# PSUM bank handover between the gate transpose and the result spread in the expert pass loop of a MoE encoder layer

A Trainium2 kernel in raw Bass, reviewed for correctness before it was run.

## The reference

~~~python
import jax, jax.numpy as jnp
from jax import lax
import numpy as np
D_MODEL = 1024
BATCH = 1
SEQ = 256
DEPTH = 1
HEAD_DIM = 64
N_HEADS_A = 8
N_KV_HEADS_A = 2
N_HEADS_B = 8
MIX_WIDTH = (N_HEADS_A + N_HEADS_B) * HEAD_DIM
DILATED_BRANCHES = ((128, 1), (512, 4), (2048, 16))
Q_BLOCK = 128
GRID_W = 64
ROPE_THETA = 10000.0
N_EXPERTS = 32
TOP_K = 4
D_FF = D_MODEL
SWIGLU_LIMIT = 7.0
SWIGLU_ALPHA = 1.702
EXPERT_BLOCK = 128
EPS = 1e-6
SPLIT_SIZES = (N_HEADS_A * HEAD_DIM, N_KV_HEADS_A * HEAD_DIM, N_KV_HEADS_A * HEAD_DIM,
               N_HEADS_B * HEAD_DIM, N_HEADS_B * HEAD_DIM, N_HEADS_B * HEAD_DIM)
IN_WIDTH = sum(SPLIT_SIZES)
SPLIT_POINTS = tuple(int(v) for v in np.cumsum(SPLIT_SIZES)[:-1])
kernel_name = "hymba_grid_dilated_moe_encoder"
def rms_norm(x, g):
    x32 = x.astype(jnp.float32)
    y = x32 * lax.rsqrt(jnp.mean(x32 * x32, axis=-1, keepdims=True) + EPS)
    return (y * g.astype(jnp.float32)).astype(x.dtype)
def rope_angles(pos, dim):
    inv = ROPE_THETA ** (-jnp.arange(0, dim, 2, dtype=jnp.float32) / dim)
    return pos.astype(jnp.float32)[:, None] * inv[None, :]
def apply_rope(x, ang):
    c = jnp.cos(ang)[None, :, None, :].astype(x.dtype)
    s = jnp.sin(ang)[None, :, None, :].astype(x.dtype)
    x1, x2 = jnp.split(x, 2, axis=-1)
    return jnp.concatenate([x1 * c - x2 * s, x2 * c + x1 * s], axis=-1)
def axial_rope(x, ang_row, ang_col):
    half = HEAD_DIM // 2
    return jnp.concatenate([apply_rope(x[..., :half], ang_row),
                            apply_rope(x[..., half:], ang_col)], axis=-1)
def grid_attention(q, k, v):
    B, S = q.shape[:2]
    G = N_HEADS_A // N_KV_HEADS_A
    nq = S // Q_BLOCK
    scale = HEAD_DIM ** -0.5
    qb = q.reshape(B, nq, Q_BLOCK, N_KV_HEADS_A, G, HEAD_DIM).transpose(1, 0, 2, 3, 4, 5)
    def block(qi):
        s = jnp.einsum('bqhgd,bkhd->bhgqk', qi, k).astype(jnp.float32) * scale
        p = jax.nn.softmax(s, axis=-1).astype(v.dtype)
        return jnp.einsum('bhgqk,bkhd->bqhgd', p, v)
    o = lax.map(block, qb)
    return o.transpose(1, 0, 2, 3, 4, 5).reshape(B, S, N_HEADS_A * HEAD_DIM)
def dilated_attention(q, k, v):
    B, S, H, _ = q.shape
    nq = S // Q_BLOCK
    scale = HEAD_DIM ** -0.5
    def block(i):
        start = i * Q_BLOCK
        qi = lax.dynamic_slice_in_dim(q, start, Q_BLOCK, axis=1)
        t = start + jnp.arange(Q_BLOCK)
        outs, lses = [], []
        for window, dil in DILATED_BRANCHES:
            r = window // (2 * dil)
            idx = t[:, None] + dil * jnp.arange(-r, r + 1)[None, :]
            valid = (idx >= 0) & (idx < S)
            idxc = jnp.clip(idx, 0, S - 1)
            kg = jnp.take(k, idxc, axis=1)
            vg = jnp.take(v, idxc, axis=1)
            s = jnp.einsum('bqhd,bqjhd->bhqj', qi, kg).astype(jnp.float32) * scale
            s = jnp.where(valid[None, None], s, -1e30)
            lse = jax.nn.logsumexp(s, axis=-1, keepdims=True)
            p = jnp.exp(s - lse).astype(v.dtype)
            outs.append(jnp.einsum('bhqj,bqjhd->bqhd', p, vg))
            lses.append(lse[..., 0])
        w = jax.nn.softmax(jnp.stack(lses, axis=0), axis=0)
        w = w.transpose(0, 1, 3, 2)[..., None].astype(v.dtype)
        return jnp.sum(jnp.stack(outs, axis=0) * w, axis=0)
    o = lax.map(block, jnp.arange(nq))
    return o.transpose(1, 0, 2, 3, 4).reshape(B, S, H * HEAD_DIM)
def moe_ffn(h, w_router, b_router, w_gate, b_gate, w_up, b_up, w_down, b_down):
    N, D = h.shape
    logits = (h @ w_router + b_router).astype(jnp.float32)
    top_vals, top_idx = lax.top_k(logits, TOP_K)
    gates = jax.nn.softmax(top_vals, axis=-1)
    NK = N * TOP_K
    e_flat = top_idx.reshape(NK)
    tok_flat = jnp.arange(NK) // TOP_K
    g_flat = gates.reshape(NK)
    order = jnp.argsort(e_flat)
    e_sorted, tok_sorted, g_sorted = e_flat[order], tok_flat[order], g_flat[order]
    counts = jax.ops.segment_sum(jnp.ones((NK,), jnp.int32), e_flat, num_segments=N_EXPERTS)
    starts = jnp.cumsum(counts) - counts
    pad_counts = (counts + EXPERT_BLOCK - 1) // EXPERT_BLOCK * EXPERT_BLOCK
    pad_ends = jnp.cumsum(pad_counts)
    pad_starts = pad_ends - pad_counts
    dest = pad_starts[e_sorted] + (jnp.arange(NK) - starts[e_sorted])
    NB = (NK + EXPERT_BLOCK - 1) // EXPERT_BLOCK + N_EXPERTS
    rows = NB * EXPERT_BLOCK
    row_tok = jnp.zeros((rows,), jnp.int32).at[dest].set(tok_sorted)
    row_w = jnp.zeros((rows,), jnp.float32).at[dest].set(g_sorted)
    block_e = jnp.clip(jnp.searchsorted(pad_ends, jnp.arange(NB) * EXPERT_BLOCK, side='right'),
                       0, N_EXPERTS - 1)
    def expert_block(args):
        e, toks, wts = args
        xb = h[toks]
        g = xb @ w_gate[e] + b_gate[e]
        u = xb @ w_up[e] + b_up[e]
        g = jnp.minimum(g, SWIGLU_LIMIT)
        u = jnp.clip(u, -SWIGLU_LIMIT, SWIGLU_LIMIT)
        act = (u + 1.0) * (g * jax.nn.sigmoid(SWIGLU_ALPHA * g))
        return (act @ w_down[e] + b_down[e]) * wts[:, None].astype(h.dtype)
    ys = lax.map(expert_block, (block_e, row_tok.reshape(NB, EXPERT_BLOCK),
                                row_w.reshape(NB, EXPERT_BLOCK)))
    return jax.ops.segment_sum(ys.reshape(rows, D), row_tok, num_segments=N)
def setup_inputs(seed: int = 0) -> dict:
    key = jax.random.key(seed)
    ks = jax.random.split(key, 20)
    f32 = jnp.float32
    nrm = lambda k, shape, s: jax.random.normal(k, shape, f32) * s
    gain = lambda k, shape: 1.0 + 0.1 * jax.random.normal(k, shape, f32)
    L, E = DEPTH, N_EXPERTS
    return {
        "x": jax.random.normal(ks[0], (BATCH, SEQ, D_MODEL), f32),
        "attn_norm": gain(ks[1], (L, D_MODEL)),
        "w_in": nrm(ks[2], (L, D_MODEL, IN_WIDTH), D_MODEL ** -0.5),
        "q_norm": gain(ks[3], (L, HEAD_DIM)),
        "k_norm": gain(ks[4], (L, HEAD_DIM)),
        "out_norm_a": gain(ks[5], (L, N_HEADS_A * HEAD_DIM)),
        "out_norm_b": gain(ks[6], (L, N_HEADS_B * HEAD_DIM)),
        "w_out": nrm(ks[7], (L, MIX_WIDTH, D_MODEL), MIX_WIDTH ** -0.5),
        "ffn_norm": gain(ks[8], (L, D_MODEL)),
        "w_router": nrm(ks[9], (L, D_MODEL, E), D_MODEL ** -0.5),
        "b_router": nrm(ks[10], (L, E), 0.01),
        "w_gate": nrm(ks[11], (L, E, D_MODEL, D_FF), D_MODEL ** -0.5),
        "b_gate": nrm(ks[12], (L, E, D_FF), 0.01),
        "w_up": nrm(ks[13], (L, E, D_MODEL, D_FF), D_MODEL ** -0.5),
        "b_up": nrm(ks[14], (L, E, D_FF), 0.01),
        "w_down": nrm(ks[15], (L, E, D_FF, D_MODEL), D_FF ** -0.5),
        "b_down": nrm(ks[16], (L, E, D_MODEL), 0.01),
        "final_norm": gain(ks[17], (D_MODEL,)),
    }
def reference(x, attn_norm, w_in, q_norm, k_norm, out_norm_a, out_norm_b, w_out,
              ffn_norm, w_router, b_router, w_gate, b_gate, w_up, b_up, w_down, b_down,
              final_norm):
    B, S, D = x.shape
    ROWS = S // GRID_W
    pos = jnp.arange(S)
    row = jnp.repeat(jnp.arange(ROWS), GRID_W)
    col = jnp.tile(jnp.arange(GRID_W), ROWS)
    ang_row = rope_angles(row, HEAD_DIM // 2)
    ang_col = rope_angles(col, HEAD_DIM // 2)
    ang_1d = rope_angles(pos, HEAD_DIM)
    for l in range(DEPTH):
        hn = rms_norm(x, attn_norm[l])
        proj = hn @ w_in[l]
        qa, ka, va, qb, kb, vb = jnp.split(proj, SPLIT_POINTS, axis=-1)
        qa = qa.reshape(B, S, N_HEADS_A, HEAD_DIM)
        ka = ka.reshape(B, S, N_KV_HEADS_A, HEAD_DIM)
        va = va.reshape(B, S, N_KV_HEADS_A, HEAD_DIM)
        qa = axial_rope(rms_norm(qa, q_norm[l]), ang_row, ang_col)
        ka = axial_rope(rms_norm(ka, k_norm[l]), ang_row, ang_col)
        oa = grid_attention(qa, ka, va)
        qb = apply_rope(qb.reshape(B, S, N_HEADS_B, HEAD_DIM), ang_1d)
        kb = apply_rope(kb.reshape(B, S, N_HEADS_B, HEAD_DIM), ang_1d)
        vb = vb.reshape(B, S, N_HEADS_B, HEAD_DIM)
        ob = dilated_attention(qb, kb, vb)
        mix = jnp.concatenate([rms_norm(oa, out_norm_a[l]), rms_norm(ob, out_norm_b[l])], axis=-1)
        x = x + mix @ w_out[l]
        hf = rms_norm(x, ffn_norm[l]).reshape(B * S, D)
        y = moe_ffn(hf, w_router[l], b_router[l], w_gate[l], b_gate[l],
                    w_up[l], b_up[l], w_down[l], b_down[l])
        x = x + y.reshape(B, S, D).astype(x.dtype)
    return rms_norm(x, final_norm)
_drawn_inputs = setup_inputs
def setup_inputs(seed=0):
    import zlib
    import numpy as np
    out = dict(_drawn_inputs(seed))
    spreads = {}
    factors = {'b_gate': 8.0, 'b_up': 24.16, 'b_down': 8.0}
    for name, (base, spread) in spreads.items():
        noise = np.random.default_rng([zlib.crc32(name.encode()), seed]).standard_normal(out[name].shape)
        drawn = base * np.exp(spread * noise) if base else spread * noise
        out[name] = __import__('jax').numpy.asarray(drawn.astype(out[name].dtype))
    for name, factor in factors.items():
        out[name] = (out[name] * factor).astype(out[name].dtype)
    return out
~~~

## The kernel before

This version deadlocked:

~~~text
DeadlockException: Deadlock detected!
simulate(): machine quiescent with 44 timeline(s) still parked — deadlock:
  core 0 I-1320: parked on DeviceAcquire { device: Engine { engine: PE, component: WAIT_STAGE }, role: OTHER, parts: DeviceParts { mask: 65535, mode: 0 } }
  core 0 I-1320: parked on SemWait { wait: SyncWait { sync_type: semaphore, id: 227, ant_name: Some("added3"), wait_mode: sem_ge_reg, wait_value: None, wait_reg: Some("PE_tmp_1275") }, receive_overhead_ns: 29 }
  core 0 I-1321: parked on DeviceAcquire { device: Engine { engine: PE, component: WAIT_STAGE }, role: OTHER, parts: DeviceParts { mask: 65535, mode: 0 } }
  core 0 I-1322: parked on DeviceAcquire { device: Engine { engine: PE, component: WAIT_STAGE }, role: OTHER, parts: DeviceParts { mask: 65535, mode: 0 } }
  core 0 I-1323: parked on DeviceAcquire { device: Engine { engine: PE, component: WAIT_STAGE }, role: OTHER, parts: DeviceParts { mask: 65535, mode: 0 } }
  core 0 I-1325: parked on DeviceAcquire { device: Engine { engine: PE, component: WAIT_STAGE }, role: OTHER, parts: DeviceParts { mask: 65535, mode: 0 } }
  core 0 I-1326: parked on DeviceAcquire { device: Engine { engine: PE, component: WAIT_STAGE }, role: OTHER, parts: DeviceParts { mask: 65535, mode: 0 } }
  core 0 I-1327: parked on DeviceAcquire { device: Engine { engine: PE, component: WAIT_STAGE }, role: OTHER, parts: DeviceParts { mask: 65535, mode: 0 } }
[cut]
~~~

Parts that the change does not touch are left out, as marked.

~~~python
from contextlib import ExitStack
import concourse.bass as bass
import numpy as np
from concourse import mybir
ALU = mybir.AluOpType
ACT = mybir.ActivationFunctionType
AX = mybir.AxisListType
F32 = mybir.dt.float32
I32 = mybir.dt.int32
P = 128
SEQ = 256
D = 1024
TC = SEQ // P
KC = D // P
HD = 64
HEADS_A, KV_A, HEADS_B = 8, 2, 8
HEADS = HEADS_A + HEADS_B
GROUP_A = HEADS_A // KV_A
BRANCHES = ((128, 1), (512, 4), (2048, 16))
GRID_W = 64
THETA = 10000.0
E = 32
TOP_K = 4
F = 1024
FC = F // P
LIMIT = 7.0
ALPHA = 1.702
EPS = 1e-6
SCALE = HD ** -0.5
SLOTS = 64
MAX_PASSES = E + SEQ * TOP_K // SLOTS - 1
TABLE = MAX_PASSES + 1
UNITS = 12
UNIT = 2 * F
NOT_ROUTED = -16384.0
C_ID = 0
C_TRI = C_ID + P
C_TRI_IN = C_TRI + P
C_ONE = C_TRI_IN + E
C_IOTA = C_ONE + P
C_COSA = C_IOTA + 2 * SLOTS
C_SINA = C_COSA + TC * HD
C_COSB = C_SINA + TC * HD
C_SINB = C_COSB + TC * HD
C_LOGM = C_SINB + TC * HD
C_END = C_LOGM + TC * SEQ
PROJ = (
# ... lines 48 to 53 left out
PROJ_UNITS = 9
PROJ_BANK = (4, 5, 6, 7, 0, 1, 5, 6, 7, 0)
S_BANK = (3, 4, 1)
PT_BANK = (5, 6)
O_BANK = (7, 0)
OP_BANK = (5, 6, 7, 0)
SP_BANK = (7, 6, 3, 4)
R_MAX = 3
R_SEL = 14
R_NPASS = 20
R_WT = 22
R_PICK = 28
R_PSUM = 31
# ... lines 67 to 92 left out
def encoder_kernel(nc, x, attn_norm, w_in, q_norm, k_norm, out_norm_a, out_norm_b, w_out,
                   ffn_norm, w_router, b_router, w_gate, b_gate, w_up, b_up, w_down, b_down,
                   final_norm, consts, out):
    with ExitStack() as ctx:
        def sb(name, shape, dt=F32):
            return ctx.enter_context(nc.sbuf_tensor(name, shape, dt))
        def sem(name):
            return ctx.enter_context(nc.semaphore(name))
# ... lines 101 to 168 left out
        GT = temp(512 * 11, SEQ)
        S = temp(512 * 12, TC * SLOTS).rearrange("p (c s) -> p c s", s=SLOTS)
        G = temp(512 * 13, TC * 2 * SLOTS).rearrange("p (c s) -> p c s", s=2 * SLOTS)
# ... lines 172 to 174 left out
        banks = [ctx.enter_context(nc.psum_tensor(f"bank{i}", [P, 512], F32)) for i in range(8)]
# ... lines 176 to 247 left out
        spread = [sem(f"spread{i}") for i in range(4)]
        added = [sem(f"added{i}") for i in range(4)]
        fin_scaled = sem("fin_scaled")
        fin_ready = sem("fin_ready")
        block = ctx.enter_context(nc.Block())
        w_by_unit = [(w, 2 * j) for w in (w_gate, w_up, w_down) for j in range(4)]
        def load_unit(sp, u, e):
            w, k = w_by_unit[u]
            src = w[0, e, k * P:(k + 2) * P, :] if isinstance(e, int) else \
                w[0, bass.ds(e, 1), k * P:(k + 2) * P, :].rearrange("e r n -> (e r) n")
            sp.dma_start(unit(u).rearrange("p (k n) -> p k n", k=2),
# ... lines 259 to 298 left out
        def _(act):
# ... lines 300 to 337 left out
            def exps(h):
# ... lines 339 to 342 left out
                for c in range(TC):
                    src = banks[S_BANK[h % 3]][:, c * SEQ:(c + 1) * SEQ] if h < HEADS_A else masked[:, b, c, :]
                    last = act.activation(prob[:, b, c, :], src, ACT.Exp, bias=nmx[:, h, c:c + 1],
                                          scale=SCALE if h < HEADS_A else 1.0, accum_out=rs[:, c, h:h + 1])
                last.then_inc(prob_ready, 1)
            for i in range(HEADS + 3):
# ... lines 349 to 380 left out
            passes = act.value_load(tab[0:1, TABLE + E - 1:TABLE + E], min_val=1, max_val=MAX_PASSES)
            def one_pass(p, first):
                act.wait_ge(unit_used[3], p + 1)
                if not first:
                    act.wait_ge(gate_turned, p)
                act.activation(grow, banks[1][:, :], ACT.Copy).then_inc(grow_ready, 1)
                act.wait_ge(gate_clamped, p + 1)
                act.activation(sg, g2, ACT.Sigmoid, scale=ALPHA).then_inc(sig_ready, 1)
                if not first:
                    turned_slots(p)
                act.wait_ge(unit_used[7], p + 1)
# ... lines 392 to 401 left out
            for c in range(TC):
                act.wait_ge(added[2 * c], passes + 1)
                act.wait_ge(added[2 * c + 1], passes + 1)
                sum_squares(acc[:, c, :], wo_flat[:, c * D:(c + 1) * D], 8 + c)
            roots(5, 8, 10)
        @block.tensor
        def _(pe):
# ... lines 409 to 433 left out
                        pe.wait_ge(v_ready, 3)
                    for k in range(KC):
                        pe.wait_ge(proj_in[u0 + k // rows], 16)
                        pe.wait_ge(hT_ready, k // 2 + 1)
                        if i == 3 and k == 0:
                            pe.wait_ge(gains_ready, 1)
                        last = pe.matmul(banks[PROJ_BANK[i]][:, 0:width], hT[:, k, c * P:(c + 1) * P],
                                         unit(u0 + k // rows)[:, (k % rows) * width:(k % rows + 1) * width],
                                         start=(k == 0), stop=(k == KC - 1))
                    last.then_inc(proj_done, 1)
            def turn_pairs(src, pairs, bank):
                for n, pair in enumerate(pairs):
                    for c in range(TC):
                        last = pe.transpose(banks[bank][:, n * SEQ + c * P:n * SEQ + (c + 1) * P],
                                            src[:, c, pair * P:(pair + 1) * P], ident)
                last.then_inc(qk_turned, 1)
            project(0)
            project(1)
            project(2)
            pe.wait_ge(rope_ready, 4)
            turn_pairs(qr, (0, 1), 2)
            turn_pairs(qr, (2, 3), 3)
            turn_pairs(kr, (0,), 4)
            project(3)
            project(4)
            pe.wait_ge(rope_ready, 6)
            pe.wait_ge(v_ready, 4)
            turn_pairs(qr, (4, 5), 1)
            pe.wait_ge(qkT_ready, 1)
            turn_pairs(qr, (6, 7), 2)
            def scores(h):
                if h < HEADS_A:
                    row, pair, kpair = (h // GROUP_A) * HD, h % GROUP_A, 0
                    pe.wait_ge(qkT_ready, 3)
                else:
                    row, pair = (h % 2) * HD, h // 2
                    kpair = 1 + (h - HEADS_A) // 2
                    pe.wait_ge(qkT_ready, 7)
                if h == 2:
                    pe.wait_ge(qkT_ready, 7)
                if h >= 3:
                    pe.wait_ge(prob_ready, h - 2)
                for c in range(TC):
                    last = pe.matmul(banks[S_BANK[h % 3]][:, c * SEQ:(c + 1) * SEQ],
                                     qT[row:row + HD, pair, c * P:(c + 1) * P], kT[row:row + HD, kpair, :],
                                     start=True, stop=True)
                last.then_inc(scores_done, 1)
            def turn_probs(h):
                pe.wait_ge(prob_ready, h + 1)
                if h < 2:
                    pe.wait_ge(rope_ready, 5 + h)
                else:
                    wait_probT(h - 2)
                for kc in range(TC):
                    for c in range(TC):
                        last = pe.transpose(banks[PT_BANK[h % 2]][:, kc * SEQ + c * P:kc * SEQ + (c + 1) * P],
                                            prob[:, h % 2, c, kc * P:(kc + 1) * P], ident)
                last.then_inc(prob_turned, 1)
            def wait_probT(h):
                if h < HEADS_A:
                    pe.wait_ge(probTa_ready, h + 1)
                else:
                    pe.wait_ge(probTb_ready, h - HEADS_A + 1)
            def weigh_values(h):
                wait_probT(h)
                bank = O_BANK[(h // 4) % 2]
                if h < 8 and h % 4 == 0:
                    pe.wait_ge(rope_ready, 7 + h // 4)
                if h >= 8 and h % 4 == 0:
                    pe.wait_ge(o_ready, h // 4 - 1)
                vh = h // GROUP_A if h < HEADS_A else KV_A + h - HEADS_A
                for c in range(TC):
                    for kc in range(TC):
                        last = pe.matmul(banks[bank][:, c * 256 + (h % 4) * HD:c * 256 + (h % 4 + 1) * HD],
                                         probT[:, h % 2, kc, c * P:(c + 1) * P], vv[:, kc, vh * HD:(vh + 1) * HD],
                                         start=(kc == 0), stop=(kc == TC - 1))
                last.then_inc(pv_done, 1)
            for i in range(HEADS + 3):
                if i < HEADS:
                    scores(i)
                if i == 1:
                    pe.wait_ge(rope_ready, 8)
                    pe.wait_ge(qkT_ready, 5)
                    turn_pairs(kr, (1, 2), 1)
                    turn_pairs(kr, (3, 4), 2)
                if 0 <= i - 2 < HEADS:
                    turn_probs(i - 2)
                if 0 <= i - 3 < HEADS:
                    weigh_values(i - 3)
            pe.wait_ge(o_scaled, 2 * TC)
            turn_rows(o, 1)
            for c in range(TC):
                for n in range(2):
                    for k in range(KC):
                        pe.wait_ge(hT_ready, 4 + k // 2 + 1)
                        pe.wait_ge(wout_in[k // 2], 16)
                        last = pe.matmul(banks[OP_BANK[2 * c + n]][:, :], hT[:, k, c * P:(c + 1) * P],
                                         wout[:, k, n * 512:(n + 1) * 512], start=(k == 0), stop=(k == KC - 1))
                    last.then_inc(oproj_done, 1)
            pe.wait_ge(xs_done, 2 * TC)
            turn_rows(xs, 1)
            pe.wait_ge(wr_in, 16)
            for c in range(TC):
                for k in range(KC):
                    pe.wait_ge(hT_ready, 8 + k // 2 + 1)
                    last = pe.matmul(banks[5][:, c * E:(c + 1) * E], hT[:, k, c * P:(c + 1) * P], wr[:, k, :],
                                     start=(k == 0), stop=(k == KC - 1))
            last.then_inc(logits_done, 1)
            pe.wait_ge(r_step, R_SEL)
            pe.matmul(banks[6][:, 0:E], tri, sel[:, 0, :], start=True, stop=True)
            pe.matmul(banks[6][:, E:2 * E], tri, sel[:, 1, :], start=True, stop=False)
            pe.matmul(banks[6][:, E:2 * E], ones, sel[:, 0, :], start=False, stop=True)
            pe.matmul(banks[6][0:E, 2 * E:2 * E + 1], sel[:, 0, :], ones[:, 0:1], start=True, stop=False)
            pe.matmul(banks[6][0:E, 2 * E:2 * E + 1], sel[:, 1, :], ones[:, 0:1], start=False, stop=True)\
              .then_inc(ranks_done, 1)
            pe.wait_ge(r_step, R_NPASS)
            pe.matmul(banks[0][0:E, 0:1], tri_in, npass[:, 3:4], start=True, stop=True).then_inc(cum_done, 1)
            pe.wait_ge(r_step, R_WT)
            for c in range(TC):
                pe.transpose(banks[1][0:E, c * P:(c + 1) * P], rkc[:, c, :], ident)
                last = pe.transpose(banks[1][0:E, SEQ + c * P:SEQ + (c + 1) * P], wt[:, c, :], ident)
            last.then_inc(turned_done, 1)
            pe.wait_ge(r_step, R_PICK)
            pe.matmul(banks[2][0:1, 0:TABLE], ones[0:E, 0:1], ohA[:, :], start=True, stop=True)
            pe.matmul(banks[2][0:1, TABLE:TABLE + E], cum[:, 0:1], ident[0:E, 0:E], start=True, stop=True)
            pe.matmul(banks[2][:, 128:128 + TABLE], ones[0:E, :], ohz[:, :], start=True, stop=True)
            for c in range(TC):
                for j in range(2):
                    at = 192 + (2 * j + c) * TABLE
                    last = pe.matmul(banks[2][:, at:at + TABLE], rT[:, j, c * P:(c + 1) * P], oh[:, :],
                                     start=True, stop=True)
            last.then_inc(picks_done, 1)
            pe.wait_ge(bg_in, 16)
            pe.wait_ge(bu_in, 16)
            for j, b in enumerate((bg, bu)):
                for m in range(FC):
                    last = pe.matmul(banks[3 if j == 0 else 7][:, m * TABLE:(m + 1) * TABLE],
                                     b[:, m * P:(m + 1) * P], oh[:, :], start=True, stop=True)
                last.then_inc(biases_done, 1)
            pe.wait_ge(bd_in, 16)
            pe.wait_ge(r_step, R_PSUM)
            for c in range(TC):
                for n in range(2):
                    if 2 * c + n == 0:
                        pe.wait_ge(biasu_ready, 1)
                        pe.wait_ge(biasg_ready, 1)
                    pe.matmul(banks[SP_BANK[2 * c + n]][:, :], rT[:, 1, c * P:(c + 1) * P], bd[:, n, :],
                              start=True, stop=True).then_inc(bdown_done, 1)
            pe.wait_ge(tab_ready, 1)
            passes = pe.value_load(tab[0:1, TABLE + E - 1:TABLE + E], min_val=1, max_val=MAX_PASSES)
            def gather(n_ready):
                pe.wait_ge(S_ready, n_ready)
                for k in range(KC):
                    for c in range(TC):
                        last = pe.matmul(banks[0][:, k * SLOTS:(k + 1) * SLOTS], xs[:, c, k * P:(k + 1) * P],
                                         S[:, c, :], start=(c == 0), stop=(c == TC - 1))
                last.then_inc(gathered, 1)
            def product(bank, src, units, landed):
                for u in units:
                    pe.wait_ge(unit_in[u], landed)
                    for kk in range(2):
                        k = 2 * (u % 4) + kk
                        for half in range(2):
                            last = pe.matmul(banks[bank][half * SLOTS:(half + 1) * SLOTS, :], src(k),
                                             unit(u)[:, kk * F + half * 512:kk * F + (half + 1) * 512],
                                             start=(k == 0), stop=(k == KC - 1))
                    last.then_inc(unit_used[u], 1)
            def turn(bank, src, done):
                for m in range(FC // 2):
                    last = pe.transpose(banks[bank][:, m * P:(m + 1) * P], src[:, m * P:(m + 1) * P], ident)
                last.then_inc(done, 1)
            def turn_slots(p):
                pe.wait_ge(added[1], p)
                pe.wait_ge(G_ready, p)
                for c in range(TC):
                    last = pe.transpose(banks[6][:, c * P:(c + 1) * P], G[:, c, :], ident)
                last.then_inc(G_turned, 1)
            def spread_results(p, bank4_read):
                pe.wait_ge(GT_ready, p)
                pe.wait_ge(yrows_ready, p)
                pe.wait_ge(added[0], p)
                for i in range(4):
                    c, n = i // 2, i % 2
                    if i == 3:
                        pe.wait_ge(gate_biased, bank4_read)
                    half = slice(n * SLOTS, (n + 1) * SLOTS)
                    pe.matmul(banks[SP_BANK[i]][:, :], GT[half, c * P:(c + 1) * P], yrows[half, :],
                              start=True, stop=True).then_inc(spread[i], 1)
            def one_pass(p, first):
                expert = pe.value_load(tab[0:1, bass.ds(p, 1)], min_val=0, max_val=E)
                landed = 16 if first else pe.snap(expert * 16 + 16)
                pe.wait_ge(xT_ready, p + 1)
                if not first:
                    pe.wait_ge(grow_ready, p)
                product(1, lambda k: xT[:, k, :], range(0, 4), landed)
                if not first:
                    turn_slots(p)
                    pe.wait_ge(urow_ready, p)
                product(2, lambda k: xT[:, k, :], range(4, 6), landed)
                pe.wait_ge(grow_ready, p + 1)
                pe.wait_ge(added[3], p + 1)
                turn(4, grow, gate_turned)
                product(2, lambda k: xT[:, k, :], range(6, 8), landed)
                if not first:
                    spread_results(p, p + 1)
                    pe.wait_ge(up_biased, p)
                pe.wait_ge(urow_ready, p + 1)
                turn(5, urow, up_turned)
                gather(p + 2)
                pe.wait_ge(act_ready, p + 1)
                pe.wait_ge(added[2], p + 1)
                product(3, lambda k: act_t[:, act_at(k):act_at(k) + SLOTS], range(8, 12), landed)
            def act_at(k):
                return (k % 4) * 2 * SLOTS + (k // 4) * SLOTS
            gather(1)
            one_pass(0, True)
            with pe.Fori(1, passes) as p:
                one_pass(p, False)
            turn_slots(passes)
            spread_results(passes, passes)
        @block.vector
        def _(dve):
            def means(n_sq, n, a, b, width):
                dve.wait_ge(sq_done, n_sq)
                dve.tensor_scalar(ms[:, a:b], ss[:, a:b], 1.0 / width, EPS, ALU.mult, ALU.add).then_inc(ms_done, 1)
                dve.wait_ge(rt_done, n)
                dve.reciprocal(rstd[:, a:b], rt[:, a:b]).then_inc(rstd_done, 1)
                dve.wait_ge(rstd_done, n)
            for c in range(TC):
                dve.wait_ge(x_in[c], 16)
                means(c + 1, c + 1, c, c + 1, D)
                dve.tensor_scalar(xs[:, c, :], acc[:, c, :], rstd[:, c:c + 1], None, ALU.mult).then_inc(xs_done, 1)
            dve.wait_ge(gains_turned, 1)
            dve.tensor_copy(gains[:, :], banks[7][:, 0:3 * KC]).then_inc(gains_ready, 1)
            dve.wait_ge(gains_ready, 1)
            def scaled_rows(rounds, bank0, col):
                for j in range(KC // 2):
                    dve.wait_ge(x_turned, 4 * rounds + j + 1)
                    g = gains[:, col + 2 * j:col + 2 * j + 2].unsqueeze(2).broadcast_to([P, 2, SEQ])
                    dve.tensor_tensor(hT[:, 2 * j:2 * j + 2, :],
                                      banks[bank0 + j][:, :].rearrange("p (k s) -> p k s", k=2), g, ALU.mult)\
                       .then_inc(hT_ready, 1)
            scaled_rows(0, 0, 0)
            dve.wait_ge(cst_in, 16)
            for i in range(2):
                dve.wait_ge(qkg_in[i], 16)
                for c in range(TC):
                    dve.tensor_tensor(rot[:, i, 0, c, :], table(C_COSA)[:, c, :], qkg[:, i, :], ALU.mult)
                    for a, b in ((0, 16), (16, 0), (32, 48), (48, 32)):
                        last = dve.tensor_tensor(rot[:, i, 1, c, a:a + 16], table(C_SINA)[:, c, a:a + 16],
                                                 qkg[:, i, b:b + 16], ALU.mult)
            last.then_inc(rot_ready, 1)
            dve.wait_ge(rot_ready, 1)
            def bc(t, heads):
                return t.unsqueeze(1).broadcast_to([P, heads, t.shape[-1]])
            n_rope = 0
            def rotate(src, dst, view, heads, half, cos, sin):
                nonlocal n_rope
                n_rope += 1
                w = heads * HD
                t1, t2 = work[:, 0, 0:w], work[:, 1, 0:w]
                if n_rope > 1:
                    dve.wait_ge(rope_ready, n_rope - 1)
                dve.tensor_tensor(t1.rearrange("p (h d) -> p h d", d=HD), src.rearrange("p (h d) -> p h d", d=HD),
                                  bc(cos, heads), ALU.mult)
                for at in range(0, HD, half):
                    other = at + half if at // half % 2 == 0 else at - half
                    last = dve.tensor_tensor(
                        t2.rearrange("p (h d) -> p h d", d=HD)[:, :, at:at + half],
                        src.rearrange("p (h d) -> p h d", d=HD)[:, :, other:other + half],
                        bc(sin[:, at:at + half], heads), ALU.mult)
                last.then_inc(rot_parts, 1)
                dve.wait_ge(rot_parts, n_rope)
                dve.tensor_tensor(dst, view(t1), view(t2), ALU.add).then_inc(rope_ready, 1)
            def by_head(t):
                return t.rearrange("p (h d) -> p h d", d=HD)
            def by_pair(t):
                return t.rearrange("p (two j d) -> p two j d", two=2, d=HD)
            for i, heads in enumerate((HEADS_A, HEADS_A, KV_A, KV_A)):
                c, is_k = i % 2, i // 2
                w = heads * HD
                dve.wait_ge(hsq_done, i + 1)
                dve.tensor_reduce(hss[:, i, 0:heads], by_head(work[:, 3, 0:w]), AX.X, ALU.add).then_inc(hss_done, 1)
                dve.wait_ge(hss_done, i + 1)
                dve.tensor_scalar(hms[:, i, 0:heads], hss[:, i, 0:heads], 1.0 / HD, EPS, ALU.mult, ALU.add)\
                   .then_inc(hms_done, 1)
                dve.wait_ge(hrt_done, i + 1)
                dve.reciprocal(hrs[:, i, 0:heads], hrt[:, i, 0:heads]).then_inc(hrs_done, 1)
                dve.wait_ge(hrs_done, i + 1)
                t0 = work[:, 2, 0:w]
                dve.tensor_tensor(by_head(t0), by_head(banks[PROJ_BANK[i]][:, 0:w]),
                                  hrs[:, i, 0:heads].unsqueeze(2).broadcast_to([P, heads, HD]), ALU.mult)\
                   .then_inc(normed, 1)
                dve.wait_ge(normed, i + 1)
                if is_k:
                    rotate(t0, by_head(kr[:, c, 0:w]), by_head, heads, 16, rot[:, 1, 0, c, :], rot[:, 1, 1, c, :])
                else:
                    dst = qr[:, c, 0:w].rearrange("p (j two d) -> p two j d", two=2, d=HD)
                    rotate(t0, dst, by_pair, heads, 16, rot[:, 0, 0, c, :], rot[:, 0, 1, c, :])
            for i in range(6, 10):
                c = i % 2
                dve.wait_ge(proj_done, i + 1)
                dst = qr[:, c, HEADS_A * HD:] if i < 8 else kr[:, c, KV_A * HD:]
                rotate(banks[PROJ_BANK[i]][:, :], by_head(dst), by_head, HEADS_B, 32,
                       table(C_COSB)[:, c, :], table(C_SINB)[:, c, :])
            def row_max(h):
                dve.wait_ge(scores_done, h + 1)
                src = banks[S_BANK[h % 3]][:, :].rearrange("p (c k) -> p c k", c=TC)
                if h < HEADS_A:
                    dve.tensor_reduce(mx[:, h, :], src, AX.X, ALU.max).then_inc(mx_ready, 1)
                    dve.wait_ge(mx_ready, h + 1)
                    dve.tensor_scalar(nmx[:, h, :], mx[:, h, :], -SCALE, None, ALU.mult).then_inc(nmx_ready, 1)
                else:
                    dve.wait_ge(prob_ready, h - 1)
                    dve.scalar_tensor_tensor(out=masked[:, h % 2, :, :], in0=src, scalar=SCALE, in1=logm,
                                             op0=ALU.mult, op1=ALU.add).then_inc(masked_ready, 1)
                    dve.wait_ge(masked_ready, h - HEADS_A + 1)
                    dve.tensor_reduce(nmx[:, h, :], masked[:, h % 2, :, :], AX.X, ALU.max, negate=True)\
                       .then_inc(nmx_ready, 1)
            for i in range(HEADS + 3):
                if i < HEADS:
                    row_max(i)
                if 0 <= i - 2 < HEADS_A:
                    h = i - 2
                    dve.wait_ge(prob_turned, h + 1)
                    if h >= 2:
                        dve.wait_ge(pv_done, h - 1)
                    dve.tensor_copy(probT[:, h % 2, :, :].rearrange("p c k -> p (c k)"), banks[PT_BANK[h % 2]][:, :])\
                       .then_inc(probTa_ready, 1)
                if i >= 3 and (i - 3) % 4 == 3:
                    n = (i - 3) // 4
                    heads = slice(4 * n, 4 * n + 4)
                    dve.wait_ge(prob_ready, 4 * n + 4)
                    dve.reciprocal(ri[:, :, heads], rs[:, :, heads]).then_inc(ri_ready, 1)
                    dve.wait_ge(ri_ready, n + 1)
                    dve.wait_ge(pv_done, 4 * n + 4)
                    for c in range(TC):
                        last = dve.tensor_tensor(by_head(o[:, c, 256 * n:256 * (n + 1)]),
                                                 by_head(banks[O_BANK[n % 2]][:, c * 256:(c + 1) * 256]),
                                                 ri[:, c, heads].unsqueeze(2).broadcast_to([P, 4, HD]), ALU.mult)
                    last.then_inc(o_ready, 1)
            means(6, 3, 2, 6, 512)
            for half in range(2):
                for c in range(TC):
                    part = o[:, c, half * 512:(half + 1) * 512]
                    dve.tensor_scalar(part, part, rstd[:, 2 + 2 * half + c:3 + 2 * half + c], None, ALU.mult)\
                       .then_inc(o_scaled, 1)
            scaled_rows(1, 1, 2 * KC)
            for i in range(4):
                c, n = i // 2, i % 2
                part = acc[:, c, n * 512:(n + 1) * 512]
                dve.wait_ge(oproj_done, i + 1)
                dve.tensor_tensor(part, banks[OP_BANK[i]][:, :], part, ALU.add).then_inc(x1_ready, 1)
            means(8, 4, 6, 8, D)
            for c in range(TC):
                dve.tensor_scalar(xs[:, c, :], acc[:, c, :], rstd[:, 6 + c:7 + c], None, ALU.mult).then_inc(xs_done, 1)
            scaled_rows(2, 1, KC)
            n_step = 0
            def step(ins):
                nonlocal n_step
                n_step += 1
                ins.then_inc(r_step, 1)
                dve.wait_ge(r_step, n_step)
            for b in range(2):
                dve.memset(scan[:, b, :, 0:E // 2], 0.0)
            dve.wait_ge(logits_done, 1)
            dve.wait_ge(brt_in, 16)
            step(dve.tensor_tensor(lg[:, :, :], banks[5][:, 0:TC * E].rearrange("p (c e) -> p c e", c=TC),
                                   brt[:, :].unsqueeze(1).broadcast_to([P, TC, E]), ALU.add))
            for c in range(TC):
                last = dve.max(m8[:, c, :], lg[:, c, :])
            step(last)
            step(dve.tensor_scalar(nv0[:, :], m8[:, :, 0], -1.0, None, ALU.mult))
            assert n_step == R_MAX
            kth = m8[:, :, TOP_K - 1:TOP_K].broadcast_to([P, TC, E])
            pad = E // 2
            dve.tensor_tensor(gt[:, :, :], lg[:, :, :], kth, ALU.is_gt)
            dve.tensor_tensor(eq[:, :, :], lg[:, :, :], kth, ALU.is_equal)
            step(dve.tensor_tensor(scan[:, 0, :, pad:], lg[:, :, :], kth, ALU.is_equal))
            step(dve.tensor_reduce(more[:, :], gt[:, :, :], AX.X, ALU.add))
            step(dve.tensor_scalar(room[:, :], more[:, :], -1.0, float(TOP_K), ALU.mult, ALU.add))
            b = 0
            for shift in (1, 2, 4, 8, 16):
                step(dve.tensor_tensor(scan[:, 1 - b, :, pad:], scan[:, b, :, pad:],
                                       scan[:, b, :, pad - shift:pad + E - shift], ALU.add))
                b = 1 - b
            step(dve.tensor_tensor(ew[:, :, :], scan[:, b, :, pad:], room[:, :].unsqueeze(2).broadcast_to([P, TC, E]),
                                   ALU.is_le))
            step(dve.tensor_tensor(ew[:, :, :], ew[:, :, :], eq[:, :, :], ALU.mult))
            step(dve.tensor_tensor(sel[:, :, :], ew[:, :, :], gt[:, :, :], ALU.add))
            assert n_step == R_SEL
            dve.wait_ge(exp_ready, 1)
            step(dve.tensor_tensor(ew[:, :, :], ex[:, :, :], sel[:, :, :], ALU.mult))
            step(dve.tensor_reduce(den[:, :], ew[:, :, :], AX.X, ALU.add))
            step(dve.reciprocal(rden[:, :], den[:, :]))
            step(dve.tensor_tensor(wt[:, :, :], ew[:, :, :], rden[:, :].unsqueeze(2).broadcast_to([P, TC, E]), ALU.mult))
            dve.wait_ge(ranks_done, 1)
            count = banks[6][0:E, 2 * E:2 * E + 1]
            dve.tensor_scalar(npass[:, 0:1], count, float(SLOTS), 1.0, ALU.is_gt, ALU.add)
            dve.tensor_scalar(npass[:, 1:2], count, float(2 * SLOTS), None, ALU.is_gt)
            step(dve.tensor_scalar(npass[:, 2:3], count, float(3 * SLOTS), None, ALU.is_gt))
# ... lines 835 to 882 left out
            def add_up(p):
                for i in range(4):
                    c, n = i // 2, i % 2
                    part = acc[:, c, n * 512:(n + 1) * 512]
                    dve.wait_ge(spread[i], p)
                    dve.wait_ge(added[i], p)
                    dve.tensor_tensor(part, banks[SP_BANK[i]][:, :], part, ALU.add).then_inc(added[i], 1)
            slots_of(0)
            dve.wait_ge(biases_done, 1)
            dve.tensor_copy(bias_p[:, 0, :, :].rearrange("p m q -> p (m q)"), banks[3][:, 0:FC * TABLE])\
               .then_inc(biasg_ready, 1)
            for i in range(4):
                c, n = i // 2, i % 2
                part = acc[:, c, n * 512:(n + 1) * 512]
                dve.wait_ge(bdown_done, i + 1)
                dve.tensor_tensor(part, banks[SP_BANK[i]][:, :], part, ALU.add).then_inc(added[i], 1)
            tokens_out(1)
            dve.wait_ge(biasg_ready, 1)
            dve.wait_ge(biasu_ready, 1)
            def one_pass(p, first):
                dve.wait_ge(gate_turned, p + 1)
                with_bias(g1, 4, 0, p).then_inc(gate_biased, 1)
# ... lines 905 to 910 left out
                dve.tensor_tensor(gs, g2, sg, ALU.mult).then_inc(gs_ready, 1)
                if not first:
                    add_up(p)
                dve.wait_ge(up_turned, p + 1)
# ... lines 915 to 918 left out
                dve.wait_ge(gs_ready, p + 1)
                if not first:
                    dve.wait_ge(unit_used[UNITS - 1], p)
                dve.scalar_tensor_tensor(out=act_t, in0=u2, scalar=1.0, in1=gs, op0=ALU.add, op1=ALU.mult)\
                   .then_inc(act_ready, 1)
                tokens_out(p + 2)
                if not first:
                    dve.wait_ge(G_turned, p)
                gated_slots_of(p)
# ... lines 928 to 939 left out
INS = ("x", "attn_norm", "w_in", "q_norm", "k_norm", "out_norm_a", "out_norm_b", "w_out", "ffn_norm",
       "w_router", "b_router", "w_gate", "b_gate", "w_up", "b_up", "w_down", "b_down", "final_norm")
def kernel(**inputs):
# ... lines 943 to 949 left out
    for name, a in arrays.items():
        args.append(nc.dram_tensor(name, a.shape, F32, kind="ExternalInput").ap())
    out = nc.dram_tensor("out", arrays["x"].shape, F32, kind="ExternalOutput").ap()
# ... lines 953 to 956 left out
~~~

## The change

The expert loop shares PSUM bank 4 between two uses. It holds the transposed gate rows of pass p, and later the fourth quarter of the spread results, which the Vector engine adds into `acc`. Since `spread_results(p, p + 1)` now follows the gate transpose in the same pass, the transpose should wait only until the previous spread has been added up. The wait on `added[3]` is therefore set to 1 for the peeled first pass and to `p` inside the loop.

~~~diff
--- before.py
+++ after.py
@@ -630,9 +630,9 @@
                     turn_slots(p)
                     pe.wait_ge(urow_ready, p)
                 product(2, lambda k: xT[:, k, :], range(4, 6), landed)
                 pe.wait_ge(grow_ready, p + 1)
-                pe.wait_ge(added[3], p + 1)
+                pe.wait_ge(added[3], 1 if first else p)
                 turn(4, grow, gate_turned)
                 product(2, lambda k: xT[:, k, :], range(6, 8), landed)
                 if not first:
                     spread_results(p, p + 1)
~~~

## The check

The check is the build for the chip, then a run in the instruction-level simulator with its race detector on. The run must end, and the outputs must be finite and agree with the reference within bounds. The ways it can end:

A. it passes
B. a data race: two accesses to the same memory (SBUF, PSUM or DRAM) that nothing orders, a PSUM bank conflict among them
C. a semaphore race: a wait that different increments can meet, or an increment or clear that is not ordered with a wait and can change what the wait sees
D. deadlock or hang: instructions wait on each other for ever, whether the build finds the cycle, the simulator stops, or the run times out
E. NaN or inf turns up in an output or on the way
F. wrong values: finite, but they differ from the reference by more than the check allows
G. a read of memory that was never written or still holds another tile's data, or an access out of bounds
H. the build refuses the kernel: no space, an operand or instruction that the hardware rules do not allow, or a check of the builder such as low-precision accumulation
I. the chip stops the program with an error

## The review, before the run

**Value of the changed wait.** Only the Vector engine increments `added[3]`. The `bdown` loop before the passes takes it to 1. `add_up(p)` runs for p from 1 to `passes` and takes it from p to p+1.

In pass p the Tensor engine runs `turn(4, grow, gate_turned)`, then `product(2, ..., range(6, 8), ...)`, then `spread_results(p, p + 1)`. Before the transpose of pass p, the last value spread into bank 4 is the one `add_up(p-1)` reads, which leaves the count at p.
- Pass 0 needs 1, for the b_down add out of bank 4.
- Pass 1 needs 1, because nothing was spread in pass 0.
- Pass 2 needs 2.

`1 if first else p` gives exactly these values. The old p+1 needed `add_up(p)`, which needs `spread[i] >= p` from matmuls later in the same instruction stream. That explains the park on `added3` through a register.

**Bank 4, other edges.** The transpose of pass p overwrites the gate of pass p-1. The `grow_ready >= p+1` wait orders this. ScalarE produced that copy after its earlier wait `gate_clamped >= p`, and the clamp follows the bias read in VectorE order. The spread into bank 4 waits `gate_biased >= p+1`.

In the tail, `spread_results(passes, passes)` does not wait on `added[3]`. Its fourth matmul overwrites what `add_up(passes-1)` reads when there are at least two passes. The Tensor engine has already waited `act_ready >= passes`, and VectorE increments that after the add. The edge is closed by in-order completion.

**Other banks, steady state.**
- Bank 7: `added[0] >= p` before the spread. Safe.
- Bank 6: `added[1] >= p` before the G transpose, `GT_ready >= p` before the spread overwrites it. Safe.
- Bank 3: `yrows_ready >= p` before the spread, `added[2] >= p+1` before the down product. p+1 is right here, because this product comes after the spread of the same pass.
- Bank 5: `up_biased >= p`. Banks 1 and 2: `grow_ready >= p`, `urow_ready >= p`. Bank 0: `xT_ready >= p+1` precedes `gather(p + 2)`. Safe.

**Walk of pass 1 for a second cycle.** `gate_turned` reaches 2, VectorE biases and clamps, and ScalarE takes the sigmoid. ScalarE then runs `turned_slots(1)`, which raises `GT_ready` to 1. The Tensor engine finishes the up product without needing VectorE, then passes `GT_ready`, `yrows_ready` and `added[0]` at 1 and spreads. `gate_biased` is already 2. VectorE finishes `gs`, adds all four quarters and takes `added[*]` to 2. The up transpose, `act_ready` 2 and `added[2] >= 2` follow. No wait points forward. The tail takes `added[*]` to passes+1, which ScalarE awaits.

**SBUF reuse.** `act_t` is guarded by `unit_used[UNITS - 1] >= p`. G is guarded by `G_turned >= p`, and `grow` by `gate_turned >= p`. GT is rewritten only after `G_turned` p, which follows the previous spread in Tensor order. `acc` is guarded by the self-wait `added[i] >= p`.

**Accumulation bits.** The up product is split around the gate transpose, which writes another bank, so the open group in bank 2 keeps its bits. The two halves of each product lie in different quadrants, so their start flags do not clear each other. This agrees with the Trainium skill's page on PSUM, which describes clearing per bank and quadrant.

**Semaphore form.** Each semaphore on this path has one incrementing engine. Register waits on `p` already occur, as in `pe.wait_ge(yrows_ready, p)`, so the build should accept the line.

**Least trusted.** The omitted ScalarE lines that copy `urow` and `yrows`, and the omitted VectorE lines around `slots_of`, deserve the least trust. The deadlocked run never got past the gate transpose of pass 1, so the rest of the loop body is unexercised in that run. The visible counts leave no contradiction there.

Chances: A 0.79, B 0.06, C 0.02, D 0.06, E 0.01, F 0.04, G 0.01, H 0.01, I 0.00.

Forecast: A

## The result

The version passed the check.

## Why

**The cycle that was there.** In the loop body the Tensor engine meets, in this order, `pe.wait_ge(added[3], p + 1)`, then `turn(4, grow, gate_turned)`, then `spread_results(p, p + 1)`. `added[3]` stands at 1 after the `bdown` adds. On trip p = 1 the old line asked for 2.

In the lines shown, only `add_up(1)` can supply that 2, and it first waits `dve.wait_ge(spread[i], p)`. The matmuls that raise `spread[i]` come after the wait in the same Tensor stream. The earlier run shows this: I-1320 is parked on `added3` with `sem_ge_reg`. The peeled pass compares with an immediate, so this is a loop trip, and trip 1 cannot be passed.

**The new count.** `add_up(p)` takes `added[3]` from p to p+1. Before the transpose on trip p, the last add out of bank 4 is `add_up(p - 1)`, or the `bdown` add on the peeled pass and on trip 1. The needed values are 1, 1, 2, 3 and so on, which is `1 if first else p`. The changed wait no longer asks for work that lies later in the same stream.

**Why the transpose must stay ahead of the spread.** The spread waits `pe.wait_ge(GT_ready, p)`. On loop trip p ScalarE calls `turned_slots(p)` only after `act.wait_ge(gate_clamped, p + 1)`, and the clamp needs this trip's gate transpose. If `turned_slots` is what raises `GT_ready` (its body is left out), moving the spread above the transpose to satisfy the old p+1 would close another cycle. Not run.

**Bank 4 inside a trip.** VectorE reads the transposed gate in `with_bias(g1, 4, 0, p).then_inc(gate_biased, 1)`. The fourth spread matmul waits `pe.wait_ge(gate_biased, bank4_read)` with p+1. The `GT_ready` path through ScalarE probably orders the same pair, so this wait may be a second guard.

**Bank 3.** `pe.wait_ge(added[2], p + 1)` keeps p+1 rightly. It stands after `spread_results` in code order, so `add_up(p)` can already run. Placed above the spread, it would deadlock as the old `added[3]` wait did. Not run.

**The tail.** `spread_results(passes, passes)` has no wait on `added[3]`. The Tensor engine has waited `act_ready` up to `passes`, and VectorE raises it after `add_up(passes - 1)` in its own order. The race detector let the run pass.

**Split group in bank 2.** The gate transpose runs between the two parts of the up product, but writes bank 4. The Trainium skill's PSUM page limits the clearing of written bits to the bank and quadrants written, and the outputs agreed with the reference.

**Not settled.** The `act_ready` edge that covers the tail also covers the transpose on each later trip. The loop wait may therefore be redundant, and the pass does not show that a smaller value would race. The `urow` and `yrows` copies are left out; the passing run speaks for them only on the inputs used.

## On a chip

The simulator pass leaves open whether the tail's reuse of bank 4, ordered only indirectly, is clean on a chip. It rests on a later VectorE increment implying that an earlier VectorE read has finished; the skill's PSUM page says that a collision in one bank and quadrant raises an error there. No chip run is shown.

## The review in hindsight

The deciding step was to set the count after `add_up(p)` beside the code order of `turn` and `spread_results`, and to list the need as 1, 1, 2 for passes 0, 1 and 2. That explained the old park and fixed the new value. The walk through trip 1 then looked for a second cycle instead of stopping at the first.

There are two small flaws. "The transpose of pass p overwrites the gate of pass p-1" is true only for p = 1. From trip 2 on, the spread of the previous trip has already replaced that gate, and it is the spread that is overwritten.

The review used `act_ready` to close the tail, but did not carry the same argument back to the loop. There it would have shown that the changed wait is probably doubled, so that a value too high was the main danger and a value too low less of one. Neither point affects the forecast.

## What to carry to other kernels

When a wait sits in a loop body, write down the semaphore's value before the loop and after each trip, then find where the increment it asks for is enabled in code order. If that place lies after the wait in the same engine's stream, the wait cannot ask for this trip's value: check whether the previous trip's value covers the access it guards, and if it does not, the code order has to change or the two uses need separate banks or buffers.

Two waits on sister semaphores in one loop body may rightly differ by one when the producing step lies between them, as `added[3]` and `added[2]` do here. Check the peeled first trip and the tail separately.
